# A change to a kernel

A Trainium2 kernel in Tile. Each change is traced through the code before it is run; then its result is given, and at the end why.

## The inputs

From the reference program:

~~~python
D_MODEL = 1024
BATCH = 1
SEQ = 1024
DEPTH = 2
CTX_LEN = 256
GRID_W = 64
N_MIXERS = 3
EPS = 1e-6
D_FF = 4 * D_MODEL
ATTN_HEADS = 8
ATTN_HD = D_MODEL // ATTN_HEADS // 2
ATTN_VD = 2 * ATTN_HD
QK_COLS = ATTN_HEADS * 2 * ATTN_HD
V_COLS = ATTN_HEADS * ATTN_VD
Q_BLOCK = 128
ROPE_BASE = 10000.0
S5_GROUP = 16
S5_GROUPS = D_MODEL // S5_GROUP
S5_STATE = 64
S5_CHUNK = 128
LRU_BW = 256
LRU_WIDTH = ((4 * D_MODEL // 3 + LRU_BW - 1) // LRU_BW) * LRU_BW
LRU_BLOCKS = LRU_WIDTH // LRU_BW
LRU_C = 8.0
CONV_W = 4
CONV_LEFT = 2
kernel_name = "hybrid_diffattn_s5_rglru_ctxprefix"
~~~

The reference program's inputs, by name, type and shape:

~~~text
x: float32 [1, 1024, 1024]
c: float32 [1, 1024]
ctx: float32 [1, 256, 1024]
c_ctx: float32 [1024]
ada_w: float32 [2, 1024, 6144]
ada_b: float32 [2, 6144]
norm_g: float32 [2, 4, 1024]
mlp_w1: float32 [2, 1024, 4096]
mlp_w2: float32 [2, 4096, 1024]
attn_w_qkv: float32 [1, 1024, 3072]
attn_w_o: float32 [1, 1024, 1024]
attn_lambda: float32 [1, 4, 64]
attn_subln: float32 [1, 128]
s5_a_re: float32 [1, 2, 64, 64]
s5_a_im: float32 [1, 2, 64, 64]
s5_b_re: float32 [1, 2, 64, 64, 16]
s5_b_im: float32 [1, 2, 64, 64, 16]
s5_c_re: float32 [1, 2, 64, 16, 64]
s5_c_im: float32 [1, 2, 64, 16, 64]
s5_log_dt: float32 [1, 2, 64]
s5_d: float32 [1, 1024]
s5_w_glu: float32 [1, 1024, 2048]
lru_w_in: float32 [0, 1024, 3072]
lru_conv_w: float32 [0, 4, 1536]
lru_conv_b: float32 [0, 1536]
lru_w_gate: float32 [0, 2, 2, 6, 256, 256]
lru_b_gate: float32 [0, 2, 2, 1536]
lru_a_param: float32 [0, 2, 1536]
lru_w_out: float32 [0, 1536, 1024]
~~~

## The kernel

This version passes the check below. Parts that the changes do not touch are left out, as marked.

~~~python
import numpy as np
import concourse.bass as bass
import concourse.tile as tile
from concourse import mybir
F32 = mybir.dt.float32
F32R = mybir.dt.float32r
I32 = mybir.dt.int32
AF = mybir.ActivationFunctionType
ALU = mybir.AluOpType
AX = mybir.AxisListType
KB = 256
EPS = 1e-6
# ... lines 13 to 52 left out
class Prog:
    def __init__(self, tc, I, out, dbg=None, stop=None):
        self.tc, self.nc, self.I, self.out = tc, tc.nc, I, out
# ... lines 56 to 72 left out
    def bank(self, i, n=512):
        return self.PS[:, i * 512 : i * 512 + n]
# ... lines 75 to 81 left out
    def drain(self):
        while self.bg:
            self.step()
    def stages(self, fns, gap=None):
        at = max([self.epi_at] + [at + len(f) for at, f in self.epi]) if gap is None else self.epi_at
# ... lines 87 to 109 left out
    def rms(self, src, junk):
        st = self.stat.next()
        self.nc.scalar.activation(junk, src, AF.Square, scale=1.0 / 32, accum_out=st[:, 0:1])
# ... lines 113 to 116 left out
        nc, I = self.nc, self.I
# ... lines 118 to 266 left out
    def to_feature(self, tiles, A, B, hi, lo, banks, tmps, k, eng=None, act=False, whole=False):
        nc = self.nc
        b = banks.next()
        n = 128 * len(tiles)
        for i, t in enumerate(tiles):
# ... lines 272 to 286 left out
    def v_norm(self, xs):
        tiles = []
        for x in xs:
            for sl in range(2):
                r = self.rms(x[:, sl], self.f0(4.5, 1024))
                self.nc.gpsimd.tensor_scalar(x[:, sl], x[:, sl], r, 1.0, ALU.mult, ALU.mult)
                tiles.append(x[:, sl])
        return tiles
    def phase_v(self):
        nc, I = self.nc, self.I
# ... lines 297 to 299 left out
        banks = [Ring([self.bank(i) for i in b]) for b in ((4, 6), (4, 6, 7), (4, 6, 7))]
        proj = Ring([self.bank(i) for i in range(4)])
# ... lines 302 to 314 left out
        def feature(g, k, eng=None):
            m = 1 if g == 2 else 0
            self.to_feature(tiles[g], A[:, m], B[:, m], self.hT[g][0], self.hT[g][1], banks[g], tmps[g], k, eng, k % 2 == 1)
# ... lines 318 to 328 left out
        tiles = [self.v_norm(self.x0)]
        acc = self.bank(5)
        for q in range(4):
            for seg, bank, ws in zip((1, 0), (5, 7), self.quarter0 if q == 0 else [None] * 2):
                self.ada_quarter(ws or self.ada_quarter_load(0, seg, q), 0, seg, q, self.bank(bank))
# ... lines 334 to 342 left out
        tiles.append(self.v_norm(self.x_load(1)))
# ... lines 344 to 348 left out
        tiles.append(self.v_norm(self.x_load(2)))
# ... lines 350 to 365 left out
                if nb and n == 1:
                    queries = self.b_start()
                if nb and n:
                    next(queries, None)
                self.step(6 if nb and n else 7)
        self.drain()
        for _ in queries:
            pass
    def proj_weights(self, h, T):
        wq = self.I["attn_w_qkv"][0].rearrange("(k p) n -> p k n", p=128)
        raw = shaped(self.raw.next(), (8, 128))
        self.dma(raw, wq[:, :, 1024 * T + 128 * h : 1024 * T + 128 * h + 128])
        wt = []
        def split(half):
            hi, lo = self.wr.next()
            self.split(hi, lo, raw[:, 4 * half : 4 * half + 4], self.nc.gpsimd)
            wt.extend((hi[:, j], lo[:, j]) for j in range(4))
            return wt
        return split
    def proj_group(self, h, T, g, wt, bank=None):
        nc = self.nc
        n, c0 = self.G_TOK[g], (256, 768, 0)[g]
        b = (self.qb.next() if bank is None else bank)[:, 0:n]
        scale = 1.0 if T else -0.125
        t = slice(c0 - 256, c0 + 256)
        hT = self.hT[g]
        q, sw, qc, s = self.rq, self.rs, self.rc, self.stg[:, :, 0:n]
        def product(k):
            return lambda: self.mm3(b, wt[k][0], wt[k][1], hT[0][:, k], hT[1][:, k], k == 0, k == 7)
        def out():
            dst = self.Kd if T else self.Qd
            self.dma(dst[h % 2, :, :, c0 : c0 + n].rearrange("l p n -> p l n"), s.bitcast(F32))
        def direct():
            nc.scalar.activation(s[:, 0], b, AF.Copy, scale=scale)
            nc.vector.scalar_tensor_tensor(s[:, 1], b, scale, s[:, 0].bitcast(F32), ALU.mult, ALU.subtract)
            out()
        def evac():
            nc.scalar.activation(q, b, AF.Copy, scale=scale)
            nc.vector.scalar_tensor_tensor(qc, b, scale, self.cosT[:, t], ALU.mult, ALU.mult)
            for j in range(4):
                self.dma(sw[32 * j : 32 * j + 32], q[32 * (j ^ 1) : 32 * (j ^ 1) + 32])
        def sine():
            nc.gpsimd.tensor_tensor(sw, sw, self.sinT[:, t], ALU.mult)
        def add():
            nc.vector.tensor_tensor(qc, qc, sw, ALU.add)
        def store():
            self.split(s[:, 0], s[:, 1], qc)
            out()
        return [product(k) for k in range(8)], [direct] if g == 2 else [evac, None, sine, add, store]
    def lam_setup(self):
        nc, I = self.nc, self.I
        t, pr = self.fv(0, 256), self.fv(1, 2, 64)
        self.dma(t, I["attn_lambda"].rearrange("o a b -> o (a b)").to_broadcast((128, 256)))
        t4 = shaped(t, (2, 2, 64))
        nc.vector.tensor_tensor(pr, t4[:, :, 0], t4[:, :, 1], ALU.mult)
        st = self.lamc = self.cst.tile([128, 12], F32, name="lamc")
        nc.vector.tensor_reduce(st[:, 0:2], pr, AX.X, ALU.add)
        nc.scalar.activation(st[:, 2:4], st[:, 0:2], AF.Exp)
        nc.scalar.activation(st[:, 4:6], st[:, 2:4], AF.Ln)
        nc.vector.tensor_tensor(st[:, 4:6], st[:, 0:2], st[:, 4:6], ALU.subtract)
        nc.vector.tensor_scalar(st[:, 4:6], st[:, 4:6], 1.0, None, ALU.add)
        nc.vector.tensor_tensor(st[:, 2:4], st[:, 2:4], st[:, 4:6], ALU.mult)
        nc.vector.tensor_tensor(st[:, 6:7], st[:, 3:4], st[:, 2:3], ALU.subtract)
        nc.vector.tensor_scalar(st[:, 6:7], st[:, 6:7], -0.2, None, ALU.add)
        self.neglam = st[:, 6:7]
        self.dma(st[:, 7:8], I["attn_subln"].rearrange("o e -> e o"))
        nc.vector.tensor_scalar(st[:, 7:8], st[:, 7:8], 0.8, None, ALU.mult)
        self.sg = st[:, 7:8]
        self.ones = st[:, 8:9]
        nc.vector.memset(self.ones, 1.0)
    TERMS = ((0, 0), (0, 1), (1, 0))
    def scores(self, u, Q, K):
        mm = self.nc.tensor.matmul
        def tiles(qs, *parts):
            for n, (i, j) in enumerate(self.TERMS):
                for c, k0, k1, o in parts:
                    rows = slice(64 * c, 64 * c + 64)
                    mm(self.PS[:, o : o + k1 - k0], Q[rows, i, qs], K[j][rows, k0:k1], start=n == 0, stop=n == 2)
        if u == 0:
            for t in range(2):
# ... lines 446 to 456 stand in the diff
            for t in range(2):
                for c in range(2):
                    i = 512 * t + 1024 * c
                    ts(p[c][:, 256 * t : 256 * t + 256], self.PS[:, i : i + 256], 1.0, None, ALU.mult, ALU.min,
# ... lines 461 to 467 stand in the diff
            for t in range(2):
                x = p[c][:, 256 * t : 256 * t + 256]
                nc.scalar.activation(x, x, AF.Exp, bias=sm[:, 2 * t + c : 2 * t + c + 1], scale=-1.0,
                                     accum_out=(sn if c else s0)[:, t : t + 1])
        else:
            nc.scalar.activation(p[c], p[c], AF.Exp, bias=sm[:, c : c + 1], scale=-1.0,
                                 accum_out=sn[:, 0:1] if c else s0[:, u + 1 : u + 2])
    def combine(self, u, p, s0, sn):
        v = self.nc.vector
        for t in range(2 if u == 0 else 1):
            q = t if u == 0 else u + 1
            v.reciprocal(sn[:, 2:3], sn[:, t : t + 1])
            v.scalar_tensor_tensor(sn[:, 3:4], s0[:, q : q + 1], sn[:, 2:3], self.neglam, ALU.mult, ALU.mult)
            k = slice(256 * t, 256 * t + 256) if u == 0 else slice(0, 1280)
            v.scalar_tensor_tensor(p[0][:, k], p[1][:, k], sn[:, 3:4], p[0][:, k], ALU.mult, ALU.add)
    def w_part(self, u, w, n, tb):
        if u == 0:
            for kt in range(2):
                for t in range(2):
                    self.nc.tensor.transpose(tb[:, 256 * kt + 128 * t : 256 * kt + 128 * t + 128],
                                             w[:, 256 * t + 128 * kt : 256 * t + 128 * kt + 128], self.ident)
            return shaped(tb, (2, 256)), self.wT[0][:, 0:2], self.wT[1][:, 0:2]
        k0, k1 = ((0, 4), (4, 6), (6, 10))[n]
        for kt in range(k0, k1):
            self.nc.tensor.transpose(tb[:, 128 * (kt - k0) : 128 * (kt - k0) + 128],
                                     w[:, 128 * kt : 128 * kt + 128], self.ident)
        qs = slice(128 * ((u - 1) % 2), 128 * ((u - 1) % 2) + 128)
        return shaped(tb[:, 0 : 128 * (k1 - k0)], (k1 - k0, 128)), self.wT[0][:, k0:k1, qs], self.wT[1][:, k0:k1, qs]
    def w_evac(self, tb, hi, lo, direct):
        nc = self.nc
        if direct:
            nc.scalar.activation(hi, tb, AF.Copy)
            nc.vector.tensor_tensor(lo, tb, hi.bitcast(F32), ALU.subtract)
        else:
            m, n = tb.shape[1:]
            t = shaped(self.wraw.next()[:, 0 : m * n], (m, n))
            nc.scalar.activation(t, tb, AF.Copy)
            nc.gpsimd.tensor_scalar(hi, t, 1.0, 0.0, ALU.mult, ALU.add)
            nc.gpsimd.tensor_tensor(lo, t, hi.bitcast(F32), ALU.subtract)
    def manual(self):
        nc = self.nc
        return self.tc.manual_schedule(engines={nc.tensor.engine, nc.vector.engine, nc.scalar.engine, nc.gpsimd.engine})
    AHEAD = {0: ((1, 2), (1, 0)), 2: ((1, 1),), 3: ((0, 2),), 5: ((0, 0),), 7: ((0, 1),)}
    def b_start(self):
        self.rq, self.rs, self.rc = self.fv(0, 512), self.fv(2, 512), self.fv(4, 512)
        self.cosT, self.sinT = self.wv(8, 1024), self.wv(12, 1024)
        self.raw = Ring([self.wv(0, 1024), self.wv(4, 1024)])
        self.wr = Ring([(self.rv(4 * i, 4, 128), self.rv(4 * i + 2, 4, 128)) for i in range(3)])
        self.stg = self.rv(12, 2, 512)
        self.qb = Ring([self.bank(i) for i in (4, 5)])
        splits = [self.proj_weights(0, 1), self.proj_weights(0, 0)]
        self.dma(self.cosT, self.I["cos_t"])
        self.dma(self.sinT, self.I["sin_t"])
        post = []
        for split, T in zip(splits, (1, 0)):
            split(0)
            wt = split(1)
            for g in (2, 0, 1):
                products, rest = self.proj_group(0, T, g, wt)
                for f in products:
                    f()
                for f in post:
                    f()
                rest[0]()
                post = rest[2:]
                yield
        for f in post:
            f()
    def phase_b(self):
        nc, mm = self.nc, self.nc.tensor.matmul
        p0 = Ring([self.view(self.F1, 5 * i, (1280,)) for i in range(2)])
        p1 = self.view(self.F1, 10, (1280,))
        self.wraw = Ring([self.view(self.F1, 15 + 2 * i, (512,)) for i in range(3)])
        o = self.fv(6, 256)
        sq = self.adat
        self.raw = Ring([self.wv(0, 1024)])
        Kr = Ring([self.view(self.R1, 5 * i, (1280,)) for i in range(4)])
        Vr = Ring([self.rv(36 + 5 * i, 10, 128) for i in range(3)] + [self.view(self.R1, 20, (10, 128))])
        Qr = Ring([self.rv(51 + 2 * i, 2, 256) for i in range(2)])
        self.wT = self.rv(16, 10, 256), self.rv(26, 10, 256)
        pb = self.bank(6)
        loaded = {}
        def load_k(h, c):
            K = loaded[h, "k", c] = Kr.next()
            for k0, k1 in ((0, 256), (256, 1280)):
                self.dma(K[:, k0:k1].bitcast(F32), self.Kd[h % 2, c, :, k0:k1])
# ... lines 554 to 562 left out
        def values(h, pair):
            V = loaded[h, "v"]
            last = 2 if pair == 0 else 10
            for kt in range(last):
                self.mm3(pb[:, 0:256], V[0][:, kt], V[1][:, kt], self.wT[0][:, kt], self.wT[1][:, kt],
                         kt == 0, kt == last - 1)
        hst = self.fv(7, 3, 8, 10)
        def pair_out(h, pair):
            d = o7[pair % 2] if h == 7 else o
            nc.scalar.activation(d, pb[:, 0:256], AF.Copy)
# ... lines 573 to 575 left out
        def pair_sums(h, pair):
            for i in range(2):
                mm(pb[:, 256 + i : 257 + i], sq[:, 128 * i : 128 * i + 128], self.ones, start=True, stop=True)
            nc.scalar.activation(hst[:, 1, h, 2 * pair : 2 * pair + 2], pb[:, 256:258], AF.Copy)
# ... lines 580 to 587 left out
        def norm_rows(h):
            nc.tensor.transpose(pb[0:10, 384:512], hst[:, 2, h], self.ident)
            rT = nrb[0:10, 0:128]
            nc.scalar.activation(rT, pb[0:10, 384:512], AF.Copy)
# ... lines 592 to 617 left out
        def norm7(pair):
            b = pb[:, 256:512]
# ... lines 620 to 642 left out
        def beside7(u):
# ... lines 644 to 648 left out
            for g, k0, k1 in {0: ((2, 0, 6),), 1: ((0, 0, 3),), 2: ((0, 3, 6),), 3: ((1, 0, 3),), 4: ((1, 3, 6),)}.get(u, ()):
                c0 = (256, 768, 0)[g]
                for j in range(2):
                    self.dma(self.oT[g][j][:, k0:k1].bitcast(F32),
                             self.on[k0:k1, j, :, c0 : c0 + self.G_TOK[g]].rearrange("k p n -> p k n"))
        def wo_group(i):
            g = 2 if i > 7 else i // 4
            c0 = 128 * (i - self.G_TILES[g][0])
            b = self.bank(i - 6 if 6 < i < 8 else 7)
            def product(k):
                hh, hl = (t[:, k, c0 : c0 + 128] for t in self.oT[g])
                return lambda: self.mm3(b, hh, hl, wt6[k][0], wt6[k][1], k == 0, k == 5)
            def out():
                wsum = wsums.next()
                nc.scalar.activation(wsum, b, AF.Copy)
                self.dma(self.wod[i], wsum)
            return [product(k) for k in range(6)], [out]
        wo_order = [8, 9] + list(range(8))
        self.qb = Ring([self.bank(7)])
        load_k(0, 0)
        load_k(0, 1)
        load_q(0, 0)
        load_q(0, 1)
        load_v(0)
        units = [(h, u) for h in range(8) for u in range(9)]
        prev, todo, sums, post, tail, run7 = None, [], [], [], [], []
        split = self.proj_weights(1, 1)
        split(0)
        wts = {1: split(1)}
        def next_post():
            f = post.pop(0) if post else None
            if f:
                f()
        ready = []
        def evac():
            while ready:
                self.w_evac(*ready.pop(0))
        with self.manual():
            for n in range(72 + 5):
                h, u = units[n] if n < 72 else (8, 9)
                front = n < 72
                groups = []
                pv = todo.pop(0)[1:] if todo and todo[0][0] == n else None
                late = pv and pv[1]
                parts = 3 if prev and prev[1] else 1 if prev else 0
                if front and n - 6 >= 9 and (n - 6) % 9 < 5 and (n - 6) // 9 < 7:
                    for x in {0: (0, 1), 4: ()}.get((n - 6) % 9, ((n - 6) % 9 + 1,)):
                        norm_load((n - 6) // 9 - 1, x)
                if h == 7 and u > 5:
                    load6(u)
                if front:
                    K = loaded[h, 'k', 0], loaded[h, 'k', 1]
                    pair = (u + 1) // 2
                    Q = loaded[h, pair]
                    s0 = hst[:, 0, h]
                    p, sn, sm = (p0.next(), p1), self.stat.next(), self.stat.next()
                    if u == 5 and h < 7:
                        load_v(h + 1)
                        load_k(h + 1, 0)
                    if u == 6 and h < 7:
                        load_k(h + 1, 1)
                    if u % 2 == 0 and u < 8 and (h, pair + 1) not in loaded:
                        load_q(h, pair + 1)
                    if h < 7:
                        groups = [self.proj_group(h + 1, *a, wts[a[0]], self.bank(4) if u == 0 and i == 0 else None)
                                  for i, a in enumerate(self.AHEAD.get(u, ()))]
                    if len(groups) == 2:
                        for f in groups[0][0] + groups[0][1]:
                            f()
                    self.scores(u, Q, K)
                    if u == 8 and h < 7:
                        load_q(h + 1, 0)
                        load_q(h + 1, 1)
                    self.maxima(u, p, sm)
                if front:
                    if h < 7:
                        if u == 0:
                            qsplit = self.proj_weights(h + 1, 0)
                        if u == 5 and h < 6:
                            ksplit = self.proj_weights(h + 2, 1)
                if 65 <= n < 75:
                    groups = [wo_group(wo_order[n - 65])]
                fills = [[], [], []]
                if h >= 7 and groups:
# ... lines 733 to 739 stand in the diff
                if pv:
# ... lines 741 to 747 stand in the diff
                        evac()
                    if part == 1:
                        next_post()
                    if front and part < 2:
                        self.exps(u, part, p, sm, s0, sn)
                    if front and part == 1:
                        self.combine(u, p, s0, sn)
                    if late and part == 1:
                        evac()
                    if part == 0:
                        todo7, run7 = run7, []
                        for f in todo7:
                            f.pop(0)()
                            if f:
                                run7.append(f)
                    if part == (2 if n < 73 else 0):
                        while sums and sums[0][0] <= n:
                            sums.pop(0)[1]()
                    for f in fills[part]:
                        f()
                if pv:
                    pair_out(*pv)
                    sums.append((n + 1, lambda a=pv: pair_sums(*a)))
                    if pv[0] == 7:
                        tail.append((n + 1, pv[1]))
                next_post()
                if groups:
                    rest = groups[-1][1]
                    rest[0]()
                    post += rest[1:]
                if h < 7 and u in (0, 2):
                    wts[0] = qsplit(u // 2)
                if h < 6 and u in (6, 7):
                    wk = ksplit(u - 6)
                if u == 8 and h < 6:
                    wts[1] = wk
                if front and u % 2 == 0:
                    todo.append((n + 2, h, pair))
                prev = (h, u, p[0]) if front else None
                if 0 < h < 8:
                    if u == 3:
                        newton = norm_calc(h - 1)
                    elif u == 4:
                        newton()
                    elif u == 5:
                        norm_rows(h - 1)
                if h < 8 and n - 6 >= 9 and (n - 6) % 9 < 5 and (n - 6) // 9 < 7:
                    norm_pair((n - 6) // 9 - 1, (n - 6) % 9)
                if n == 72:
                    self.raw = Ring([self.wv(8, 1024), self.wv(12, 1024)])
                    self.wo_raws = [self.wo_load(3, 0), self.wo_load(0, 1)]
                if n == 60:
                    wload6(0)
                if n == 62:
                    wload6(1)
                    wload6(2)
                    wsplit6(0)
                if h == 7:
                    beside7(u)
                    if u > 5:
                        norm6(u)
                if tail and tail[0][0] == n:
                    run7.append(list(norm7(tail.pop(0)[1])))
    def exp_exact(self, out, x, tmp, bits):
        v = self.nc.vector
        v.tensor_scalar(out, x, -87.0, 88.0, ALU.max, ALU.min)
        v.tensor_scalar(tmp, out, float(1.0 / np.log(2.0)), MAGIC, ALU.mult, ALU.add)
        v.tensor_scalar(tmp, tmp, -MAGIC, None, ALU.add)
        for c in LN2:
            v.scalar_tensor_tensor(out, tmp, -c, out, ALU.mult, ALU.add)
        v.tensor_scalar(tmp, tmp, 127.0, float(2.0**23), ALU.add, ALU.mult)
        v.tensor_copy(bits.bitcast(I32), tmp)
        v.tensor_scalar(tmp, out, 1.0 / 40320, 1.0 / 5040, ALU.mult, ALU.add)
        for f in (720, 120, 24, 6, 2, 1, 1):
            v.tensor_tensor(tmp, tmp, out, ALU.mult)
            v.tensor_scalar(tmp, tmp, 1.0 / f, None, ALU.add)
        v.tensor_tensor(out, tmp, bits, ALU.mult)
    def wrap(self, x, tmp):
        v = self.nc.vector
        v.tensor_scalar(tmp, x, float(1.0 / TWO_PI), MAGIC, ALU.mult, ALU.add)
# ... lines 828 to 831 left out
    def s5_prep(self):
        nc, I = self.nc, self.I
        v = nc.vector
        tt, ts = v.tensor_tensor, v.tensor_scalar
        fv = self.f0
        sm = Ring([fv( 0.25 * i, 64) for i in range(18)])
        flat = lambda n: I[n][0].rearrange("d g p -> (d g) p")
        ar, ai, ld = sm.next(), sm.next(), sm.next()
# ... lines 840 to 842 left out
        t0, t1, t2, t3 = sm.next(), sm.next(), sm.next(), sm.next()
# ... lines 844 to 846 left out
        zr, zi, e1, e8 = sm.next(), sm.next(), sm.next(), sm.next()
        ts(zr, ar, dt, None, ALU.mult)
        ts(zi, ai, dt, None, ALU.mult)
        self.exp_exact(e1, zr, t0, t1)
        ts(zr, zr, 8.0, None, ALU.mult)
# ... lines 852 to 854 left out
        sn, cs = sm.next(), sm.next()
        ts(t0, zi, 0.25, None, ALU.mult)
        tt(t1, t0, t0, ALU.mult)
        for out, cf in ((sn, (1 / 362880, -1 / 5040, 1 / 120, -1 / 6, 1.0)), (cs, (1 / 40320, -1 / 720, 1 / 24, -0.5, 1.0))):
            ts(out, t1, cf[0], cf[1], ALU.mult, ALU.add)
            for c in cf[2:]:
                tt(out, out, t1, ALU.mult)
                ts(out, out, c, None, ALU.add)
        tt(sn, sn, t0, ALU.mult)
        for _ in range(2):
            tt(t0, sn, sn, ALU.mult)
            tt(sn, sn, cs, ALU.mult)
            ts(sn, sn, 2.0, None, ALU.mult)
            ts(cs, t0, -2.0, 1.0, ALU.mult, ALU.add)
        ts(zi, zi, 8.0, None, ALU.mult)
        self.wrap(zi, t0)
        lr, li = sm.next(), sm.next()
        tt(lr, e1, cs, ALU.mult)
        tt(li, e1, sn, ALU.mult)
        den, cr, ci = sm.next(), sm.next(), sm.next()
# ... lines 875 to 878 left out
        ts(t1, lr, -1.0, None, ALU.add)
# ... lines 880 to 896 left out
        for h in range(2):
# ... lines 898 to 900 left out
            ts(shaped(pc[rows, :], (32, 2)), z, PHASE, None, ALU.mult)
# ... lines 902 to 914 left out
        def rotate():
            for c in (slice(0, 8), slice(8, 16)):
                ts(tmp, r1[:, c, 1], -1.0, None, ALU.mult)
# ... lines 918 to 922 left out
        ts(r1[:, :, 0], r1[:, :, 0], -1.0, None, ALU.mult)
        ts(r1[:, :, 1], r1[:, :, 1], -1.0, None, ALU.mult)
# ... lines 925 to 931 left out
        ta, tb = fv(24.5, 64, 16), fv(28.5, 64, 16)
# ... lines 933 to 938 left out
        tt(tb, bi, cib, ALU.mult)
        tt(half(0), ta, tb, ALU.subtract)
        yield
        tt(ta, bi, crb, ALU.mult)
        tt(tb, br, cib, ALU.mult)
        tt(half(1), ta, tb, ALU.add)
# ... lines 945 to 956 left out
        for m in (1, 2, 4):
# ... lines 958 to 960 left out
            ta, tb = fv(36.5, m, 2, 64), fv(38.5, m, 2, 64)
            tt(ta, pr[:, src], fr, ALU.mult)
            tt(tb, pi[:, src], fi, ALU.mult)
            tt(pr[:, dst], ta, tb, ALU.subtract)
            tt(ta, pr[:, src], fi, ALU.mult)
            tt(tb, pi[:, src], fr, ALU.mult)
            tt(pi[:, dst], ta, tb, ALU.add)
# ... lines 968 to 989 left out
        nc, I = self.nc, self.I
# ... lines 991 to 1092 left out
    def phase_c(self):
        nc, I = self.nc, self.I
# ... lines 1095 to 1101 left out
        yb = Ring([self.bank(i) for i in range(4)])
        tb = Ring([self.bank(5), self.bank(6)])
        order = (2, 0, 1)
        def finish(g, i, y):
# ... lines 1106 to 1108 left out
            def s0():
                self.tile_dma(x0, i, x)
                st = self.stat.next()
                nc.scalar.activation(b, y, AF.Square, scale=1.0 / 32, accum_out=st[:, 1:2])
                nc.scalar.activation(b, a, AF.Square, scale=1.0 / 32, accum_out=st[:, 0:1])
# ... lines 1114 to 1126 left out
        def feature(g, k, tmps=tmps):
            m = 1 if g == 2 else 0
            return self.to_feature([t[i] for i in self.G_TILES[g]], A[:, m], B[:, m], self.hT[g][0], self.hT[g][1],
                                   tb, tmps, k, nc.vector if g == 1 and k % 2 else None, k % 2 == 1)
# ... lines 1131 to 1135 left out
        for nb in range(2):
# ... lines 1137 to 1144 left out
            for g in order:
                for i in self.G_TILES[g]:
# ... lines 1147 to 1149 left out
                    k0 = 0 if nb else 6
                    for k in range(k0, 8):
                        self.mm3(y, hh[:, k], hl[:, k], wt[k][0], wt[k][1], k == k0, k == 7)
# ... lines 1153 to 1238 left out
    def pair_products(self, w, B, mb, tmps, emit):
# ... lines 1240 to 1242 left out
        sums = {"S4": ("S2", 0, 1), "S3": ("S1", 1, 1), "A12": ("A11", 0, 0)}
        alone = "P1" in w
        for n, x, bank in self.PRODUCTS:
            b = banks[bank]
# ... lines 1247 to 1290 left out
    def mlp0_head(self):
        B = self.B = self.blocks()
        raw, ring = Ring([self.wv(8 + 2 * i, 512) for i in range(4)]), Ring([self.rv(48 + 4 * i, 2, 512) for i in range(4)])
        mb = Ring([self.bank(i) for i in (4, 7, 0, 1, 2, 3)])
# ... lines 1295 to 1308 left out
    def mlp0_up(self):
# ... lines 1310 to 1312 left out
        acc, mb = self.bank(3), Ring([self.bank(i) for i in (0, 1, 2, 4, 5, 6, 7)])
# ... lines 1314 to 1330 left out
        self.drain()
    def mlp0_start(self):
# ... lines 1333 to 1341 left out
        self.yb = Ring([self.PS[:, x : x + 1024] for x in (2048, 3072, 0)])
        self.bg = [self.s5_phases(40), self.s5_tables(40, 0, self.bank(3), self.bank(2))]
# ... lines 1344 to 1365 left out
    def mlp0_down(self):
# ... lines 1367 to 1371 left out
        self.drain()
# ... lines 1373 to 1415 left out
    def m0_tile(self, i):
# ... lines 1417 to 1419 left out
        y, junk = self.yacc[i], self.PS[:, 1024:2048]
# ... lines 1421 to 1423 left out
        def squares(z, o, row, eng):
            nc.scalar.activation(junk, z, AF.Square, scale=1.0 / 32, accum_out=ms)
# ... lines 1426 to 1428 left out
        def first(z=y, eng=pool):
            if eng is v and i < 7:
                v.tensor_tensor(w, z, G, ALU.mult)
                nc.scalar.activation(junk, z, AF.Square, scale=1.0 / 32, accum_out=ms)
# ... lines 1433 to 1451 left out
    def rms2(self, src, eps=EPS):
        nc = self.nc
        st = self.stat.next()
        for h in range(2):
            nc.scalar.activation(self.bank(3), src[:, 512 * h : 512 * h + 512], AF.Square, scale=1.0 / 32,
                                 accum_out=st[:, h : h + 1])
# ... lines 1458 to 1460 left out
    def s5(self):
# ... lines 1462 to 1467 left out
        r = self.PS[:, 1536:1856]
# ... lines 1469 to 1472 left out
        ts = [[(self.fv(x, 2, 2, 160), self.fv((12.5, 20)[d], 2, 2, 160)) for x in ((5, 29.5), (15, 17.5))[d]] for d in range(2)]
# ... lines 1474 to 1504 left out
        xbank = [self.PS[:, 848 * d : 848 * d + 688] for d in range(2)]
# ... lines 1506 to 1515 left out
        def rotate(n, d, js=(0, 1)):
            Ps, Pc = phs[(2 * n + d) % 3]
            b = xbank[d]
            for j in js:
                t = ts[d][n % 2][j]
# ... lines 1521 to 1526 left out
        def scan(n, d, cs=(0, 1)):
            for c in cs:
                t1, t2 = (t[:, c].rearrange("p x n -> p (x n)") for t in ts[d][n % 2])
                v.tensor_tensor_scan(t2, r, t1, 0.0, ALU.mult, ALU.add)
        def back(eng, n, d, j):
# ... lines 1532 to 1536 left out
            t2 = ts[d][n % 2][1][:, :, :, h]
            eng.tensor_tensor(o, t2, Ps[:, :, :, h] if j else bcast(Pc[:, :, h], 1, 2), ALU.mult)
        def ybank(n, *dims):
            return bass.AP(self.PS.tensor, self.PS.offset + 2048 + 1024 * (n % 2), [list(self.PS.ap[0]), [256, 4]] + [list(d) for d in dims])
        def ypart(n, i):
            x = 2048 + 1024 * (n % 2) + 256 * i
            return self.PS[:, x : x + 128]
        def accum(n, i=0):
            x = 2176 + 1024 * (n % 2) + 256 * i
            return self.PS[:, x : x + 128]
        def yout(n, i):
            return self.PS[:, 512 * i : 512 * i + 128] if n == 15 else ypart(n, i)
# ... lines 1549 to 1569 left out
        def gelu_half(h):
# ... lines 1571 to 1573 left out
            y = lambda *dims: bass.AP(self.PS.tensor, self.PS.offset + 64 * h, [list(self.PS.ap[0]), [512, 4]] + [list(d) for d in dims])
# ... lines 1575 to 1580 left out
        def tr(kb, g, n=0):
            for i in range(4):
                o = self.PS[:, 512 * i + 128 + 128 * g : 512 * i + 256 + 128 * g] if kb == 7 else ypart(n, i)
                nc.tensor.transpose(o, ggs[kb % 2][:, 4 * g + i].rearrange("p g c -> p (g c)"), self.ident)
        def tr_out(kb, g, n=0):
            b = ybank(n, (1, 128))
            if kb == 7:
                b = bass.AP(self.PS.tensor, self.PS.offset + 128 + 128 * g, [list(self.PS.ap[0]), [512, 4], [1, 128]])
# ... lines 1589 to 1591 left out
        tiles = {i: self.m0_tile(i) for i in range(4, 8)}
        for i in range(4, 8):
            tiles[i][0]()
# ... lines 1595 to 1599 left out
        with self.manual():
            part = lambda i, *ks: [tiles[i][k]() for k in ks]
# ... lines 1602 to 1605 left out
            tiles[4][1](y, v)
            act.activation(U[:, :, 160:192], U[:, :, 0:32], AF.Copy)
            turn(0)
            part(4, ROOT)
            phase(0, 0)
            part(4, RES, SECOND, ROOT)
# ... lines 1612 to 1614 left out
            tiles[5][1](y, v)
            part(5, ROOT)
            self.transposed(1, 2)
            self.transposed(1, 3)
            part(4, MOD)
            part(5, RES, SECOND, ROOT)
            phase(0, 1)
            part(5, MOD)
            y = self.mlp0_last(6)
            tiles[6][1](y, v)
            part(6, ROOT)
            turn(2)
            part(6, RES, SECOND, ROOT)
            y = self.mlp0_last(7)
            part(6, MOD)
            tiles[7][1](y, v)
            part(7, ROOT, RES, SECOND)
            trig(0, 0)
            part(7, ROOT, MOD)
# ... lines 1634 to 1642 left out
            for n in range(17):
# ... lines 1644 to 1661 left out
                if run:
                    rotate(n, 0, (1,))
                    t1, t2 = ts[0][n % 2]
# ... lines 1665 to 1679 left out
                if run:
                    rotate(n, 1)
                    t1, t2 = ts[1][n % 2]
# ... lines 1683 to 1770 left out
    def glu_first(self, t, b):
        tk = slice(128 * t, 128 * t + 128)
        hh, hl = self.gT[0]
        for k in range(4):
            _, hi, lo = self.gluw[k // 2]
            self.mm3(self.bank(b), hh[:, k, tk], hl[:, k, tk], hi[:, k % 2], lo[:, k % 2], k == 0, False)
    def glu(self):
        nc, I = self.nc, self.I
# ... lines 1779 to 1781 left out
        for _ in self.rows_out(1, self.bank(3)):
# ... lines 1783 to 1785 left out
        yb = Ring([self.bank(i) for i in (0, 1, 2, 4)])
        self.raw = Ring([self.wv(x, 1024) for x in (12, 8, 4, 0)])
        self.hT = self.gT
        spare = [self.hv(64 + 4 * i, 1024).bitcast(F32) for i in range(4)]
        for g in range(2):
            for nb in range(4):
# ... lines 1792 to 1801 left out
                tiles = range(4 * g, 4 * g + 4)
                bs = dict(zip(tiles, (self.bank(b) for b in (7, 4, 5, 6)))) if first else {t: yb.next() for t in tiles}
                hh, hl = self.gT[g]
                tk = lambda t: slice(128 * (t % 4), 128 * (t % 4) + 128)
                for t in tiles:
# ... lines 1807 to 1814 left out
            if g == 0:
                self.glu_done(0, y1, G, spare, tmps, Ring([self.bank(6), self.bank(7)]))
        self.advance()
        self.glu_done(1, y1, G, [self.fv(36, 1024)] + spare[1:], tmps, Ring([self.bank(3)]))
    def glu_done(self, g, y1, G, xs, tmps, tb):
# ... lines 1820 to 1835 left out
        tiles = range(4 * g, 4 * g + 4)
        for t, x in zip(tiles, xs):
            finish(t, x)
        feature = lambda k, tmps: self.to_feature([y1[t] for t in tiles], A, B, *self.hT[g], tb, tmps, k,
# ... lines 1840 to 1844 left out
    RUNS = ((0, True), (1, True), (0, False), (1, False), (0, False), (1, True), (0, False))
    ALONE = 8
    def mlp1_up(self):
# ... lines 1848 to 1852 left out
        mb = Ring([self.bank(i) for i in banks])
# ... lines 1854 to 1912 left out
    def mlp1_start(self):
        free = self.banks1[:4]
        self.sets = [[self.bank(i) for i in x] for x in (free, [i for i in range(8) if i not in free])]
# ... lines 1916 to 1940 left out
    def mlp1_prep(self, s):
# ... lines 1942 to 1944 left out
        if s >= 4:
            k1, k3 = (k[fp] for k in self.K)
            if n == 1:
                tt(k1, b, k1, ALU.subtract)
            elif n in (2, 6):
                tt(k1, k3, k1, ALU.subtract)
            elif n == 4:
                tt(k3, k3, b, ALU.subtract)
            b = k3 if n in (3, 4, 5) else k1
        self.ops[s] = self.halves(a, self.slots.next()), self.halves(b, self.slots.next())
    def mlp1_down(self):
# ... lines 1956 to 1963 left out
        def products(s, t):
            n, fp = divmod(s, 16)
            a, w = self.ops[s]
            bank, new = self.RUNS[n]
            tk = slice(128 * t, 128 * t + 128)
            self.mm3(self.sets[bank][t], a[:, 0, tk], a[:, 1, tk], w[:, 0], w[:, 1], new and fp == 0, fp == 15,
# ... lines 1970 to 1998 left out
    def mlp1_done(self, t, y, b, late=None):
# ... lines 2000 to 2004 left out
        act.activation(junk[t % 4], y[:, hs[1]], AF.Square, scale=1.0 / 32, accum_out=st[:, 1:2])
# ... lines 2006 to 2009 left out
        act.activation(junk[t % 4], first, AF.Square, scale=1.0 / 32, accum_out=st[:, 0:1])
# ... lines 2011 to 2023 left out
    def run(self):
        tc = self.tc
        pool = lambda name, **kw: tc.tile_pool(name=name, bufs=1, **kw)
        with pool("cst") as self.cst, pool("psp", space=bass.MemoryType.PSUM) as psp, \
             pool("drp", space=bass.MemoryType.DRAM) as drp, pool("hp") as hp:
            dt = lambda name, *shape: drp.tile(list(shape), F32, name=name)
            self.PS = psp.tile([128, 4096], F32, name="PS")
# ... lines 2031 to 2049 left out
            self.misc = Ring([self.bank(i) for i in range(6, 8)])
# ... lines 2051 to 2100 left out
            with pool("k1") as k1, pool("k3") as k3, pool("f5") as fp, pool("r5") as rp:
                self.K1, self.K3 = k1.tile([128, 32 * KB], F32, name="K1"), k3.tile([128, 32 * KB], F32, name="K3")
# ... lines 2103 to 2133 left out
~~~

## The check

Each version is built for the chip and then run in the instruction-level simulator with its race detector on. The run must end, and the outputs must be finite and agree with the reference within bounds. A version can fail by a data race, a semaphore race, a deadlock, NaN or inf, wrong values, a read of memory that it has not written, or a refusal by the build. The simulator fills memory that was never written with NaN and refuses most reads of bytes that still belong to an earlier tile. Tile gives a tile its slot at its first write; tiles of one tag take their slots in the order in which the code first writes them, while other ready work may be reordered; a deadlock over slots is found when the kernel is built. The race detector takes semaphore waits and drains, with what follows from them, as order. Queue order serves between TensorE's matmuls and transposes, except in the row-tile case below; on another engine it does not order a compute instruction's write after an earlier compute instruction's read, whatever the distance. It also counts as data races, when nothing orders them, two engines on one PSUM bank and 32-partition quadrant, reads included; two matmuls from different row tiles of one tiling mode into one bank and quadrant; and two Pool instructions in which different Q7 cores both read or both write the same 16 partitions, the cores being counted from each operand's start partition. A wait on an engine's compute instruction covers its earlier compute instructions. Most reads of SBUF or PSUM bytes last written under another tensor's name are refused, padding included.

## Change 1, to the kernel above

~~~diff
--- before.py
+++ after.py
@@ -446,11 +446,8 @@
                 tiles(slice(128 * t, 128 * t + 128), (0, 0, 256, 512 * t), (1, 0, 256, 1024 + 512 * t))
             return
         qs = slice(128 * ((u - 1) % 2), 128 * ((u - 1) % 2) + 128)
-        part = lambda c, k0, k1: (c, k0, k1, 1280 * c + k0)
-        tiles(qs, part(0, 1024, 1280), part(1, 256, 512))
-        self.nc.tensor.drain()
-        tiles(qs, part(0, 0, 512), part(1, 768, 1280))
-        tiles(qs, part(0, 512, 1024), part(1, 512, 768), part(1, 0, 256))
+        for k0, k1 in ((1024, 1280), (0, 512), (512, 1024)):
+            tiles(qs, *((c, k0, k1, 1536 * c + k0) for c in range(2)))
     def maxima(self, u, p, sm):
         ts = self.nc.vector.tensor_scalar
         if u == 0:
@@ -461,7 +458,7 @@
                        accum_out=sm[:, 2 * t + c : 2 * t + c + 1])
         else:
             for c in range(2):
-                ts(p[c], self.PS[:, 1280 * c : 1280 * c + 1280], 1.0, None, ALU.mult, ALU.min, accum_out=sm[:, c : c + 1])
+                ts(p[c], self.PS[:, 1536 * c : 1536 * c + 1280], 1.0, None, ALU.mult, ALU.min, accum_out=sm[:, c : c + 1])
     def exps(self, u, c, p, sm, s0, sn):
         nc = self.nc
         if u == 0:
@@ -733,7 +730,7 @@
                     fills = [groups[0][0][i : i + 2] for i in (0, 2, 4)]
                 elif groups:
                     fills = [groups[-1][0][i:j] for i, j in (((0, 4), (4, 8), (8, 8)) if u == 3 else ((0, 3), (3, 6), (6, 8)))]
-                if h < 7 and u in (2, 5, 7):
+                if h < 7 and u in (2, 3, 5, 7):
                     for f in fills[0]:
                         f()
                     fills = fills[1:] + [[]]
@@ -741,7 +738,8 @@
                     values(*pv)
                 for part in range(3):
                     if part < parts:
-                        tb = pb[:, 256:512] if part == 1 else self.bank(7 if part == 2 and not groups else 5)
+                        spare = (5, 6, 5) if u == 0 or not front else (0, 6, 1)
+                        tb = pb[:, 256:512] if part == 1 else self.bank(7 if part == 2 and not groups else spare[part])
                         t = self.w_part(prev[1], prev[2], part, tb)
                         ready.append((*t, part == 0))
                     if not late or part == 2:
~~~

### Trace

1. The hunks, in order.
 - `scores`, u > 0: the three `tiles` calls and `self.nc.tensor.drain()` go. A loop over key ranges (1024,1280), (0,512), (512,1024) replaces them, with c=1 placed at column 1536 instead of 1280.
 - `maxima`, u > 0: c=1 is read from 1536 to 2816.
 - `fills`: u=3 joins the units that run `fills[0]` before `values`.
 - `tb`: transposes of the previous unit go to bank 0 (part 0) and bank 1 (part 2 with groups) in front units with u > 0. Bank 5 stays for u = 0 and for n ≥ 72.

2. Columns and banks of the scores. `bank` gives 512 fp32 columns each.
 - c=0: 1024:1280 in bank 2, 0:512 in bank 0, 512:1024 in bank 1.
 - c=1: 2560:2816 in bank 5, 1536:2048 in bank 3, 2048:2560 in bank 4.

 No output crosses a bank and none exceeds 512 columns. The ranges cover keys 0 to 1280 once. The tuple `(c, k0, k1, 1536 * c + k0)` has the order that `for c, k0, k1, o in parts` unpacks, and the star expands the generator inside the same trip, so k0 and k1 are current.

3. Does dropping the drain leave two row tiles in one bank? `rows = slice(64 * c, 64 * c + 64)` makes c the row tile. Before, bank 2 held c=0 at 1024:1280 and c=1 at 1280:1536, and the drain stood between those two. Now c=0 owns banks 0 to 2 and c=1 owns banks 3 to 5 within one unit. That pair no longer exists.

4. Row tiles across units. At u=0, `tiles(..., (0, 0, 256, 512 * t), (1, 0, 256, 1024 + 512 * t))` puts c=0 in banks 0 and 1, c=1 in banks 2 and 3. At u=1, c=0 writes bank 2, first of all. Is the older c=1 write of bank 2 complete? `maxima` at u=0 reads `self.PS[:, i : i + 256]` with i=1024 on VectorE, which needs that matmul to have finished. The u=1 matmul overwrites the same columns and must wait for that read. The chain is matmul, read, matmul, by semaphores. From u=8 to the next head's u=0, bank 2 goes from c=0 to c=1: the u=8 `maxima` over 0:1280 lies between. Bank 3 is c=1 on both sides. Order holds.

5. Accumulation groups. In `tiles` the terms run n=0,1,2 with c=0 and c=1 alternating, so two groups are open at once. The Trainium skill's PSUM page says a first matmul clears the written bits of its whole bank in the quadrants it writes. The open pairs are banks 2 and 5, then 0 and 3, then 1 and 4; never one bank. No partial sum is lost.

6. `maxima`: c=1 reads 1536:2816, the columns just written by c=1, 1280 wide as `p[c]` is. Columns 1280:1536 and 2816:3072 are read by no unit. u=0 still uses 512t + 1024c in both places. Values match.

7. Who else uses bank 5 now that scores write it at u > 0? Transposes at u=0 write it: part 0, and part 2 when groups exist.
 - At h≥1, u=0, part 0 waits for the u=8 `maxima` read of 2560:2816. That `maxima` came a unit earlier.
 - Its evacuation is called by part 2 at the latest, within u=0. The scores of u=1 come after it in program order and wait for the reads.
 - At n=72, `prev` is (7,8), `front` is false, and `spare` is (5,6,5); the unit-71 scores in bank 5 were read by `maxima` at n=71.
 - `b_start` had bank 5 in `self.qb`; its bank readers are in `rest[0]`, already called.

8. Bank 0 for part 0. Take u=4, h=1. `self.scores` fills banks 0 to 5 and `self.maxima` is called before the part loop, so the transposes to bank 0 destroy scores only after their read is recorded; they wait for VectorE. Nothing later reads the scores: `exps` and `combine` use `p`. Then `w_evac` with direct reads bank 0 on ScalarE and VectorE. Can it still be pending when u=5 scores write bank 0? With `late`, `evac()` runs at part 1 after `combine`; otherwise at part 0. Both lie inside the unit.

 At u=1, `prev[1]` is 0 and parts is 1; all 512 columns of bank 0 are written before `shaped(tb, (2, 256))`. The late case there (pair 4, appended at u=8 for n+2) evacuates at part 1. Closed.

9. Bank 1 for part 2, used when groups exist: u=2,3,5,7 for h<7 and u=2..8 for h=7. `k0, k1` = 6, 10 gives 512 columns. Does `wo_group` clash? It uses bank 1 only for i=7, and `wo_order[9]` is 7, so n=74. By then `prev` is None and parts is 0, and no scores run. Other wo groups use bank 7, as do the projection groups left open across parts. At u=0 `groups[0]` uses bank 4 and is evacuated by `direct` before `scores`, which there stays in banks 0 to 3; at u=1 the scores of bank 4 wait for that read.

10. Could the new dependence of transposes on `maxima` close a cycle? The TensorE order is scores, early fills, values, transposes. The VectorE order is `maxima`(u), then `w_evac` and `combine`(u) later. Transposes need `combine`(u-1) and `maxima`(u), both earlier in program order and not behind any later TensorE work. Every wait points backwards, so the fixed order cannot deadlock.

11. u=3 fills: slices are (0,4), (4,8), (8,8). Four products run before `values`, four at part 0, none at part 1 or 2. All eight are called in k order, starting at k==0 and stopping at k==7, in bank 7. `wts[0]` was completed by `qsplit(1)` at the end of u=2, so wt[0..7] exist. Part 2 at u=3 has groups and goes to bank 1, clear of bank 7. `rest[0]()` follows the loop. `values` touches bank 6 alone.

12. Two engines on one bank: `PS` is one tensor, and Tile serializes accesses of two engines to one bank within a tensor. ScalarE on bank 0 against VectorE `maxima` over banks 3 to 5 is disjoint in any case. Part 1 and `values` in bank 6 are untouched. `norm_pair` is left out; whichever bank it uses, its calls stand at the unit's end and no printed line keeps a result in bank 5 over a unit.

13. Did the drain also order anything in SBUF? TensorE only reads there; writers of Q, K and wT are other engines or DMA, ordered by waits that Tile derives. No printed wait depended on the drain.

14. Weighing: no fault was found. The riskiest new access is the u=1 c=0 matmul into bank 2 after c=1 of u=0 without a drain; the `maxima` read of `self.PS[:, i : i + 256]` closes it. Next is the transpose into bank 0, closed by `maxima` before and `evac()` within the unit. The remaining doubt is the left-out lines. The forecast is a pass.

Verdict before the run: it passes the check (chance of passing: 90 in 100).

### Result

The version passed the check.

## Why change 1 passed

A near version failed with a data race:

~~~text
PsumBankConflict: PSUM bank conflict (core 0): PE WRITE(PS_66) and the earlier PE WRITE(PS_66) both use PSUM bank 2, partitions 0-31, and nothing orders them: the earlier instruction is PE instruction #1095 and engine PE is only synchronized with PE instructions through #1066. PSUM collision: two Tensor Engine matmuls from different row tiles (stationary operands at SBUF partitions 0 and 64, tiling mode 64x128) write the same PSUM bank quadrant (partitions 0-127 and 0-127) without ordering. The PE array runs different row tiles of one tiling mode concurrently; on trn2 this is NRT error 1004 (PSUM_COLLISION) at 4 or more fp32 columns per matmul and silently wrong sums at 1-2 columns.
[cut]
~~~

From that version to this one:

~~~diff
--- before.py
+++ after.py
@@ -447,8 +447,6 @@
             return
         qs = slice(128 * ((u - 1) % 2), 128 * ((u - 1) % 2) + 128)
-        part = lambda c, k0, k1: (c, k0, k1, 1280 * c + k0)
-        tiles(qs, part(0, 1024, 1280), part(1, 256, 512))
-        tiles(qs, part(0, 0, 512), part(1, 768, 1280))
-        tiles(qs, part(0, 512, 1024), part(1, 512, 768), part(1, 0, 256))
+        for k0, k1 in ((1024, 1280), (0, 512), (512, 1024)):
+            tiles(qs, *((c, k0, k1, 1536 * c + k0) for c in range(2)))
     def maxima(self, u, p, sm):
         ts = self.nc.vector.tensor_scalar
@@ -461,5 +459,5 @@
         else:
             for c in range(2):
-                ts(p[c], self.PS[:, 1280 * c : 1280 * c + 1280], 1.0, None, ALU.mult, ALU.min, accum_out=sm[:, c : c + 1])
+                ts(p[c], self.PS[:, 1536 * c : 1536 * c + 1280], 1.0, None, ALU.mult, ALU.min, accum_out=sm[:, c : c + 1])
     def exps(self, u, c, p, sm, s0, sn):
         nc = self.nc
@@ -733,5 +731,5 @@
                 elif groups:
                     fills = [groups[-1][0][i:j] for i, j in (((0, 4), (4, 8), (8, 8)) if u == 3 else ((0, 3), (3, 6), (6, 8)))]
-                if h < 7 and u in (2, 5, 7):
+                if h < 7 and u in (2, 3, 5, 7):
                     for f in fills[0]:
                         f()
@@ -741,5 +739,6 @@
                 for part in range(3):
                     if part < parts:
-                        tb = pb[:, 256:512] if part == 1 else self.bank(7 if part == 2 and not groups else 5)
+                        spare = (5, 6, 5) if u == 0 or not front else (0, 6, 1)
+                        tb = pb[:, 256:512] if part == 1 else self.bank(7 if part == 2 and not groups else spare[part])
                         t = self.w_part(prev[1], prev[2], part, tb)
                         ready.append((*t, part == 0))
~~~

The riskiest point is PSUM bank 2 once `self.nc.tensor.drain()` is gone. `rows = slice(64 * c, 64 * c + 64)` makes c the row tile, and two row tiles of one tiling mode in one bank and quadrant need real ordering; queue order on TensorE does not give it.

The line that keeps it right is `tiles(qs, *((c, k0, k1, 1536 * c + k0) for c in range(2)))`. It puts c=0 in banks 0 to 2 and c=1 in banks 3 to 5, so for u > 0 no bank holds both row tiles. `maxima` follows with `1536 * c`.

The near version also lacked the drain but kept `1280 * c + k0`. There `part(0, 1024, 1280)` covers columns 1024 to 1280 and `part(1, 768, 1280)` and `part(1, 0, 256)` cover 2048 to 2560 and 1280 to 1536. The last is bank 2 again, with c=1. The message reports just this: bank 2, stationary operands at partitions 0 and 64, tiling mode 64x128, PE synchronized only through #1066. The pair is likely `part(0, 1024, 1280)` against `part(1, 0, 256)`.

The rule is in the message and the check, and in the Trainium skill's PSUM page. The space for the wider layout comes from banks 0 and 1 taking the transposes after `maxima` has read them.

The trace in hindsight. The forecast was right. Step 3 decided it, with step 4 for the change of row tile in bank 2 between units.

Steps 7 and 9 hold. `AHEAD` gives groups in units with u > 0 and three parts at u=2, 3, 5 and 7 for h<7, and `65 <= n < 75` gives, for h=7 with n = 63 + u, groups at u=2 to 8, as step 9 counts them.

Step 14 is false where it calls the u=1 c=0 matmul into bank 2 a new access: before the change `part(0, 1024, 1280)` stood ahead of the drain, so the same write already followed the c=1 write of u=0 with only the `maxima` read between them. Step 6 is true of `maxima` only where it says that columns 2816:3072 are read by no unit: at u=0 of a later head the transposes fill all of bank 5 and `w_evac` reads it.

Step 12 rested partly on left-out lines (`norm_pair`), and step 14 left them as its doubt. The pass settles these for the simulator; the chip is not run.

To carry over. When a drain between TensorE matmuls of different row tiles of one tiling mode is removed, list the PSUM banks each row tile writes and check that none is shared without another drain or a semaphore chain, such as a read by another engine, between the writes.
